# A change to a kernel

A Trainium2 kernel in raw Bass. Each change is traced through the code before it is run; then its result is given, and at the end why.

## The inputs

From the reference program:

~~~python
D_MODEL = 1024
BATCH = 1
SEQ = 1024
DEPTH = 1
MEM_LEN = 256
HEAD_DIM = 64
MIX_WIDTH = D_MODEL
DA_WIDTH = MIX_WIDTH // 2
SB_WIDTH = MIX_WIDTH - DA_WIDTH
DA_HEADS = DA_WIDTH // (2 * HEAD_DIM)
DA_V = 2 * HEAD_DIM
SB_HEADS = SB_WIDTH // HEAD_DIM
DA_Q_COLS = DA_HEADS * 2 * HEAD_DIM
DA_K_COLS = DA_HEADS * 2 * HEAD_DIM
DA_V_COLS = DA_HEADS * DA_V
SB_COLS = SB_HEADS * HEAD_DIM
IN_COLS = DA_Q_COLS + DA_K_COLS + DA_V_COLS + 3 * SB_COLS
ROT_DIM = HEAD_DIM // 4
ROPE_THETA = 500000.0
X_HEADS = 4
X_HEAD_DIM = D_MODEL // X_HEADS
D_FF = 4 * D_MODEL
Q_BLOCK = 128
EPS = 1e-6
MIX_WIDTH_2 = D_MODEL
ATTN_WIDTH = MIX_WIDTH_2 // 2
ATTN_Q_HEADS = ATTN_WIDTH // HEAD_DIM
ATTN_KV_HEADS = 2
KV_WIDTH = ATTN_KV_HEADS * HEAD_DIM
WINDOW = 128
ATTN_BLOCK = 128
RWKV_WIDTH = MIX_WIDTH_2 // 4
RWKV_HEADS = RWKV_WIDTH // HEAD_DIM
DECAY_LORA = 64
ICLR_LORA = 64
RWKV_LN_EPS = 64e-5
GLA_VAL_WIDTH = MIX_WIDTH_2 // 4
GLA_HEADS = 4
GLA_KEY_WIDTH = GLA_VAL_WIDTH // 2
def setup_inputs(seed=0):
    out = dict(first_inputs(seed))
    for name, value in second_inputs(seed + 1).items():
        if name != "x":
            out[name + "_2"] = value
    return out
def setup_inputs(seed=0):
    import zlib
    import numpy as np
    out = dict(_drawn_inputs(seed))
    spreads = {}
    factors = {'lambda_k1': 3.172,
     'lambda_q2': 3.367,
     'g_subln': 4.938,
     'g_cross': 8.0,
     'g_mem': 8.0,
     'g_mlp': 3.213,
     'norm_post_2': 4.094,
     'attn_sinks_2': 8.0,
     'rwkv_mu_w_2': 8.0,
     'rwkv_mu_a_2': 3.406,
     'rwkv_w2_2': 2.9,
     'rwkv_a0_2': 7.812,
     'rwkv_k_k_2': 11.116,
     'rwkv_k_a_2': 4.223,
     'rwkv_ln_w_2': 5.723,
     'rwkv_ln_b_2': 36.663,
     'gla_gk_b_2': 4.56,
     'gla_norm_w_2': 7.051}
    for name, (base, spread) in spreads.items():
        noise = np.random.default_rng([zlib.crc32(name.encode()), seed]).standard_normal(out[name].shape)
        drawn = base * np.exp(spread * noise) if base else spread * noise
        out[name] = __import__('jax').numpy.asarray(drawn.astype(out[name].dtype))
    for name, factor in factors.items():
        out[name] = (out[name] * factor).astype(out[name].dtype)
    return out
~~~

## The kernel

This version passes the check below. Parts that the changes do not touch are left out, as marked.

~~~python
import concourse.bass as bass
from concourse import mybir
from concourse.alu_op_type import AluOpType as ALU
from contextlib import ExitStack
import numpy as np
P = 128
D = 1024
T = 1024
KC = D // P
NT = T // P
HALF = 512
MEM = 256
EPS = 1e-6
NEG = -1e30
LAM_INIT = 0.2
UNITS = 8
CREDIT = 2
PAD = 8
VEC = {}
for _name, _n in [("g_mix", 8), ("g_cross", 8), ("g_mem", 8), ("g_mlp", 8), ("g_final", 8),
                  ("norm_pre", 8), ("norm_post", 8), ("g_subln", 1), ("c", 8), ("ada_b", 24),
                  ("mu_w", 8), ("mu_a", 8), ("mu_rkv", 6), ("w0", 2), ("a0", 2), ("k_k", 2), ("k_a", 2),
                  ("r_k", 2), ("ln_w", 2), ("ln_b", 2), ("gk_b", 1), ("gla_norm", 1),
                  ("lam", 4), ("sinks", 8)]:
    VEC[_name] = (sum(n for _, n in VEC.values()), _n)
NVEC = sum(n for _, n in VEC.values())
CONST = {}
for _name, _n in [("ones", 128), ("inv_freq", 1), ("eps", 1), ("half_pi", 1), ("zero", 1), ("eps5", 1), ("eps_ln", 1), ("eps2", 1),
                  ("ident", 128), ("rot", 128), ("da_mask", 128), ("blk64", 128), ("neg_tri", 128), ("neg_ones", 128),
                  ("sb_mask", 128), ("sb_strict", 128),
                  ("level", 7 * 128), ("level64", 6 * 64), ("strict64", 64), ("incl64", 64), ("first_low", 64), ("gla_state", 256), ("ident64", 64)]:
    CONST[_name] = (sum(n for _, n in CONST.values()), _n)
CONST_EARLY = CONST["ident"][0]
NCONST = sum(n for _, n in CONST.values())
def constants():
    i = np.arange(P)
    c = np.zeros((P, NCONST), np.float32)
    def put(name, a):
        o, n = CONST[name]
        c[:, o:o + n] = a
    put("ident", np.eye(P))
    put("ones", 1.0)
    put("blk64", (i[:, None] // 64) == (i[None, :] // 64))
    put("neg_tri", -1.0 * (i[:, None] >= i[None, :]))
    put("neg_ones", -1.0)
# ... lines 46 to 52 stand in the diff
    put("sb_mask", NEG * (i[:, None] >= i[None, :]))
    put("sb_strict", i[:, None] < i[None, :])
# ... lines 55 to 61 stand in the diff
    j, t = j % 64, t[:, :64]
    put("level64", np.concatenate([(j >> (l + 1) == t >> (l + 1)) & (j >> l & 1 == 0) & (t >> l & 1 == 1)
                                   for l in range(6)], axis=1))
    put("strict64", j < t)
    put("incl64", j <= t)
    put("first_low", (j >> 1 == t >> 1) & (j & 1 == 1) & (t & 1 == 0))
    put("ident64", i[:, None] % 64 == np.arange(64)[None, :])
    put("gla_state", (i[:, None] // 32) == (np.arange(256)[None, :] // 64))
    put("inv_freq", f[:, None])
    put("eps", EPS)
    put("half_pi", np.pi / 2)
    put("eps5", 1e-5)
    put("eps_ln", 64e-5)
    put("eps2", EPS * EPS)
    return c
def window_bias():
    q, k = np.arange(P)[:, None], np.arange(2 * P)[None, :]
    dist = q - k + P
    b = np.zeros((P, 8, 2 * P), np.float32)
    for g in range(2):
        for par in range(2):
            for c in range(2):
                head = 4 * g + 2 * c + par
                slope = np.float32(2.0) ** np.float32(-8.0 * (head + 1) / 8)
                b[:, 4 * g + 2 * par + c] = np.where((dist >= 0) & (dist < P), -slope * dist.astype(np.float32), NEG)
    return b.reshape(P, 8 * 2 * P)
def program(nc, xT_d, memT_d, pos_d, vec_d, const_d, bias_d, lora_d, w_d, out_d):
    F = mybir.dt.float32
    R = mybir.dt.float32r
    I32 = mybir.dt.int32
    ACT = mybir.ActivationFunctionType
    AX = mybir.AxisListType.X
    ctx = ExitStack()
    with ctx:
        def sb(name, shape, dt=F):
            return ctx.enter_context(nc.sbuf_tensor(name, shape, dt))
        def with_rounded(name, shape):
            n = 4 * int(np.prod(shape[1:]))
            t = ctx.enter_context(nc.sbuf_tensor(name, shape, F, align_bytes=64))
            at = nc.sbuf_base - n
            return t, nc.alloc_sbuf_tensor_at(name + "_r", shape, R, offset=at)
        sems = {}
        def S(name):
            if name not in sems:
                sems[name] = ctx.enter_context(nc.semaphore(name))
            return sems[name]
        PS = ctx.enter_context(nc.psum_tensor("PS", [P, 8 * HALF], F))
        def bank(b, n=1):
            return PS[:, b * HALF:(b + n) * HALF]
        const = sb("const", [P, NCONST])
        vec = sb("vec", [P, NVEC])
        def cst(name):
            o, n = CONST[name]
            return const[:, o:o + n]
        def vcol(name, j=0):
            return vec[:, VEC[name][0] + j:VEC[name][0] + j + 1]
        h_all, h_r = with_rounded("h", [P, KC, PAD + T])
        u_all, u_r = with_rounded("u", [P, KC, PAD + T])
        y_all, y_r = with_rounded("y", [P, KC, T])
        hT, uT, yT = h_all[:, :, PAD:PAD + T], u_all[:, :, :], y_all[:, :, :]
        NS = 4
        w_raw = sb("w_raw", [P, 2, D])
        w_hi, w_lo = sb("w_hi", [P, 2, D], R), sb("w_lo", [P, 2, D], R)
        small = sb("small", [P, 64])
        ada = sb("ada", [P, 24])
        pos_i = sb("pos_i", [P, T], I32)
        pos_f = pos_i[:, :].bitcast(F)
        arena_t, arena_rt = with_rounded("arena", [P, 17472])
        arena, arena_r = arena_t[:, :], arena_rt[:, :]
        def U(k, lo=0, hi=T):
            return uT[:, k, PAD + lo:PAD + hi]
        def pair(high, low):
            return lambda k, lo, hi: (high(k, lo, hi), low(k, lo, hi))
        def in_u(k, lo, hi):
            return u_r[:, k, PAD + lo:PAD + hi]
        def in_h(k, lo, hi):
            return h_r[:, k, PAD + lo:PAD + hi]
        def in_y(k, lo, hi):
            return y_r[:, k, lo:hi]
        def product(pe, out, a, b, start, stop):
            first = pe.matmul(out, a[0], b[0], start=start, stop=False)
            pe.matmul(out, a[0], b[1], start=False, stop=False)
            return first, pe.matmul(out, a[1], b[0], start=False, stop=stop)
        def high(e, out, x):
            return e.activation(out, x, ACT.Copy)
        def low(e, out, x, hi_part):
            return e.tensor_tensor(out, x, hi_part.bitcast(F), ALU.subtract)
        class Arena:
            def __init__(self):
                self.at = 0
            def take(self, n):
                self.at += n
# ... lines 154 to 166 left out
        def split_panel(pool, m, raw, came, place, taken=False):
            if not taken:
                out, src = panel_high(pool, raw, came, place)
                pool.tensor_tensor(out, src, cst("ones")[:, 0:1].broadcast_to([P, D]), ALU.mult).then_inc(S("w_high"), 1)
# ... lines 171 to 204 left out
        def norm_at(table, n, item):
            names = list(table)
            return sum(len(table[x]) for x in names[:names.index(n)]) + table[n].index(item) + 1
# ... lines 208 to 218 left out
        def norm_pe(pe, n, h):
# ... lines 220 to 227 left out
            for x, k in enumerate(parts):
                m = pe.matmul(PS[:, at + c.start:at + c.stop], cst("ones"), norm_sq[table](k)[:, c], start=(x == 0), stop=(x == len(parts) - 1))
            m.then_inc(S("norm_summed"), 1)
        def norm_pe_chunk(pe, n, h, k):
            c = norm_cols(n, h)
            pe.wait_ge(S("norm_sq_ready"), norm_at(NORM_SQUARES, n, (k, h)))
            m = pe.matmul(PS[:, NB + c.start:NB + c.stop], cst("ones"), norm_sq[n](k)[:, c], start=(k == 0), stop=(k == KC - 1))
# ... lines 235 to 242 left out
        def mix_sum_pe(pe):
            c = norm_cols("mix", 0)
            for k in range(MIX_SUM + 1):
# ... lines 246 to 249 left out
                m = pe.matmul(PS[:, NB + c.start:NB + c.stop], cst("ones"), norm_sq["mix"](k)[:, c], start=(k == 0), stop=(k == MIX_SUM))
            m.then_inc(S("norm_summed"), 1)
        def norm_root(act, n, h, rs):
# ... lines 253 to 256 left out
            act.activation(rs[:, c], PS[:, o:o + c.stop - c.start], ACT.Ln, bias=cst("eps2" if n == "fin" else "eps"),
# ... lines 258 to 266 left out
        def split_from(n):
            names = list(SPLIT_PIECES)
            return sum(SPLIT_PIECES[x] for x in names[:names.index(n)])
# ... lines 270 to 343 left out
                for j in range(NS):
                    panel_in(pe, NS * i + (g0 + j))
                    panel_product(pe, n, g0 + j, gemm_banks(j, halves), halves * (NS * i + j) + 1, x, width,
                                  ready if j == 0 else None, order)
        def gemm_evac(e, n, count, width, one, done=0):
            halves = max(1, width // HALF)
            with loop(e, count // NS) as i:
                for j in range(NS):
                    for h in range(halves):
                        e.wait_ge(S("gemm_mm"), halves * (NS * i + j + done) + (GEMM_FROM[n] + h + 1))
                        one(i, j, h, gemm_banks(j, halves)[h][:, :min(width, HALF)])
        ar = Arena()
        raw = ar.take(6 * HALF).rearrange("p (c t) -> p c t", c=6)
        qh, kh = ar.take(T), ar.take(T)
        Vh = ar.take(T).rearrange("p (t f) -> p t f", t=NT)
        cosT, sinT = ar.take(T), ar.take(T)
        at_da = ar.at
        Pr = ar.take(4 * T).rearrange("p (b c t) -> p b c t", b=2, c=2)
        wgt = ar.take(2 * T).rearrange("p (b t) -> p b t", b=2)
        wgtT = ar.take(T)
        oT, osq = ar.take(T), ar.take(T)
        norm_sq["mix"] = lambda k: yT[:, k, :]
        n_rs = arena[:, at_da:at_da + T]
        ang, turns, posf = (arena[:, at_da + (1 + m) * T:at_da + (2 + m) * T] for m in range(3))
        nm = sb("nm", [P, 16])
        el = sb("el", [P, 16])
        er = sb("er", [P, 16])
        lamt = sb("lamt", [P, 8])
        gsub = sb("gsub", [P, 1])
        cact = sb("cact", [P, KC])
        UNIT_PANEL = {"q": 0, "k": 1, "v": 2}
        u_mix = pair(in_u, in_h)
        N_DA = 4
        FIRST_CHUNKS = [("q", 0, 0), ("k", 0, 0), ("q", 0, 1), ("r", 0, 0), ("r", 0, 1), ("k", 0, 1), ("r", 0, 2), ("r", 0, 3),
                        ("v", 0, 0), ("v", 0, 1), ("t", 0, 0), ("t", 0, 1)]
# ... lines 379 to 387 stand in the diff
            if w == UNITS:
                return [("w",) + WO_HALVES[s]] + ([("ada", u, 0)] if s == SB_N - 1 else [])
            t = [("t", u, 1)] if j == 0 and s == 0 else []
            if u == UNITS - 2 and s in (8, 11):
                return [("ada", u, 0)] if s == 8 else []
            return t + o + {0: [("q", w, 0)], 1: [("q", w, 1)], 3: [("k", w, 0)], 4: [("k", w, 1)], 6: [("v", w, 0)], 7: [("v", w, 1)],
                            9: [("t", w, 0)], 10: [("t", w, 1)], 11: [("ada", u, 0)]}.get(s, [])
        WO_HALVES = [(p, h) for p in range(2, KC) for h in range(2)]
        u_y1 = pair(in_u, in_y)
        Y1 = [(k, 0, T) for k in range(KC - 1)] + [(KC - 1, h * HALF, (h + 1) * HALF) for h in range(2)]
        Y1_AT = {(2, 8): (0, 1), (2, 9): (2,), (2, 10): (3,), (3, 3): (4,), (3, 5): (5,), (3, 7): (6,), (3, 10): (7,)}
        def y1_act(act, n):
            k, lo, hi = Y1[n]
            if n == 0:
                act.wait_ge(S("proj_mm"), CHUNK["v", UNITS - 1, 1] + 1)
            if k < N_DA:
                act.wait_ge(S("da_y_ready"), k + 1)
            elif n == KC - 1:
                act.wait_ge(S("sb_acc"), SB_N * (k - N_DA) + SB_ITEMS.index((3, 0)) + 1)
            else:
                act.wait_ge(S("sb_acc"), SB_N * (k - N_DA + 1))
            high(act, in_u(k, lo, hi), yT[:, k, lo:hi]).then_inc(S("split_high"), 1)
        def y1_dve(dve, n):
            k, lo, hi = Y1[n]
            dve.wait_ge(S("split_high"), split_from("y1") + n + 1)
            low(dve, in_y(k, lo, hi), yT[:, k, lo:hi], in_u(k, lo, hi)).then_inc(S("split_low"), 1)
        def y1_ready(pe, h):
            return lambda k: pe.wait_ge(*split_ready("y1", k + 1 + (h if k == KC - 1 else 0)))
        def late_chunk_dve(dve, c):
            n, (what, p, h) = CHUNK[c], c
            if n == CHUNK["w", 2, 0]:
                dve.wait_ge(*chunk_done(("t", UNITS - 1, 1)))
                dve.wait_ge(S("x_in"), 80)
                dve.wait_ge(S("x_late"), 128)
            dve.wait_ge(S("proj_mm"), n + 1)
            if what == "ada":
                dve.tensor_copy(ada[:, 3 * p:3 * p + 3], bank(n % 2)[:, 0:3]).then_inc(S("proj_evac"), 1)
# ... lines 425 to 439 left out
        CHUNK_ORDER = FIRST_CHUNKS + [c for i in range(N_DA) for s in range(NT) for c in da_chunks(i, s)] + \
            [c for j in range(UNITS - N_DA) for s in range(SB_N) for c in sb_chunks(j, s)]
        CHUNK = {c: n for n, c in enumerate(CHUNK_ORDER)}
        assert len(CHUNK) == len(CHUNK_ORDER)
        def chunk_done(c):
            return S("proj_evac"), CHUNK[c] + 1
        raw_qk = [raw[:, 2 * x:2 * x + 2, :].rearrange("p c t -> p (c t)") for x in range(2)]
        def heads(w):
            if w >= N_DA and w % 2 == 0:
                return raw_qk
            return (yT[:, 4, :], yT[:, 5, :]) if w < N_DA and w % 2 else (qh, kh)
        def values_of(w):
            flat = Vh[:, :, :].rearrange("p t f -> p (t f)") if w % 2 == 0 else yT[:, 7, :] if w < N_DA else arena[:, 13 * T:14 * T]
            return flat, flat.rearrange("p (t f) -> p t f", t=NT)
        def ada_sum(i):
            return (yT[:, 6, 0:3 * P] if i < N_DA else arena[:, 14 * T:14 * T + 3 * P])
        def chunk_pe(pe, c):
# ... lines 457 to 460 left out
            if what == "ada":
                pe.wait_ge(S("ada_sum"), 3 * w + 3)
                for x in range(3):
                    m = pe.matmul(b[:, x:x + 1], ada_sum(w)[:, x * P:(x + 1) * P], cst("ones")[:, 0:1], start=True, stop=True)
            elif what == "r":
                pe.wait_ge(*chunk_done(("qk"[h // 2], w, h % 2)))
                m = pe.matmul(b, cst("rot"), raw[:, h, :], start=True, stop=True)
            elif what == "t":
                pe.wait_ge(*chunk_done(("v", w, h)))
                m = turn_tiles(pe, n % 2, raw[:, 4 + h, :])
            elif what == "o":
                pe.wait_ge(S("osq_ready"), w + 1)
                m = pe.matmul(b, cst("ones"), osq[:, h * HALF:(h + 1) * HALF], start=True, stop=True)
# ... lines 474 to 489 left out
                m = chunk_product(pe, g, b, u_mix, h, ready=ready, free=(h == 1) if w == 0 and what == "k" else None)
            m.then_inc(S("proj_mm"), 1)
        def chunk_act(act, c):
            n, (what, w, h) = CHUNK[c], c
            if what == "w" or c == ("ada", UNITS - 1, 0):
                return
            act.wait_ge(S("proj_mm"), n + 1)
            b, cols = bank(n % 2), slice(h % 2 * HALF, (h % 2 + 1) * HALF)
            if what == "ada":
                e = act.activation(ada[:, 3 * w:3 * w + 3], b[:, 0:3], ACT.Copy)
            elif what == "r":
                e = act.activation(heads(w)[h // 2][:, cols], b, ACT.Copy)
            elif what == "t":
                e = act.activation(values_of(w)[0][:, cols], b, ACT.Copy)
            elif what == "o":
                e = act.activation(osq[:, cols], b, ACT.Ln, bias=cst("eps"), scale=1.0 / P)
            elif what == "v":
                e = act.activation(raw[:, 4 + h, :], b, ACT.Copy)
            else:
                x = UNIT_PANEL[what]
                dst = (raw_qk if w < N_DA else heads(w))[x]
                e = act.activation(dst[:, cols], b, ACT.Copy, scale=0.125 if what == "q" else 1.0)
            e.then_inc(S("proj_evac"), 1)
            if what == "o" and h == 1:
                act.wait_ge(*chunk_done(c))
                act.activation(osq, osq, ACT.Exp, scale=-0.5).then_inc(S("orstd_ready"), 1)
        def ada_dve(dve, i, x):
            n = 3 * i + x
            w = w_raw[:, 1, :]
            dve.wait_ge(w_in[1], 16 * n + 16)
            if x == 0 and i > 0:
                dve.wait_ge(*chunk_done(("ada", i - 1, 0)))
            dve.tensor_tensor(w.rearrange("p (k o) -> p k o", k=KC), w.rearrange("p (k o) -> p k o", k=KC),
                              cact[:, :].unsqueeze(2).broadcast_to([P, KC, P]), ALU.mult).then_inc(S("ada_part"), 1)
            for y, half in enumerate((4 * P, 2 * P)):
                dve.wait_ge(S("ada_part"), 3 * n + y + 1)
# ... lines 526 to 534 stand in the diff
            dve.tensor_tensor(dst, dst, raw_qk[x], ALU.add).then_inc(S("qk_ready"), 1)
        def rounds(t):
            return t if t <= 4 else 4 + 2 * (t - 4)
        def turn_tiles(pe, b, src, n=4):
            for t in range(n):
                m = pe.transpose(bank(b)[:, t * P:(t + 1) * P], src[:, t * P:(t + 1) * P], cst("ident"))
            return m
        V_MEM, V_WINDOW, V_LINEAR = 1, 2, 3
        DA_N = N_DA * NT
        def turn_rounds(g):
            return range(2 if g % NT >= 4 else 1)
        def turned(g, rd):
            return 12 * (g // NT) + rounds(g % NT) + rd + 1
        def da_scores(pe, g):
            i, s = divmod(g, NT)
            q, k = heads(i)
            kw = (s + 1) * P
            if s == 0:
                pe.wait_ge(S("qk_ready"), 2 * i + 2)
            if g >= 1:
                pe.wait_ge(S("exp_done"), 2 * g)
            for lo in range(0, kw, HALF):
                hi = min(kw, lo + HALF)
                for c in range(2):
                    r = slice(64 * c, 64 * c + 64)
                    pe.matmul(bank(2 + 2 * c, 2)[:, lo:hi], q[r, s * P:(s + 1) * P], k[r, lo:hi], start=True, stop=(hi < kw))
            for c in range(2):
                pe.matmul(bank(2 + 2 * c, 2)[:, kw - P:kw], cst("ident"), cst("da_mask"), start=False, stop=True)\
                    .then_inc(S("sc_ready"), 1)
        def da_turn(pe, g, rds):
            t = g % NT
            pe.wait_ge(S("w_ready"), g + 1)
            for rd in rds:
                if turned(g, rd) > 1:
                    pe.wait_ge(S("tr_copied"), turned(g, rd) - 1)
                for kb in range(4 * rd, min(4 * rd + 4, t + 1)):
                    m = pe.transpose(bank(6)[:, (kb % 4) * P:(kb % 4 + 1) * P], wgt[:, t % 2, kb * P:(kb + 1) * P], cst("ident"))
                m.then_inc(S("tr_ready"), 1)
        def da_values(pe, g):
            i, t = divmod(g, NT)
            pe.wait_ge(S("tr_copied"), turned(g, turn_rounds(g)[-1]))
            if t == 0:
                pe.wait_ge(*chunk_done(("t", i, 1)))
            if t % 4 == 0 and g > 0:
                pe.wait_ge(S("o_evac"), g // 4)
            for kb in range(t + 1):
                m = pe.matmul(bank(7)[:, (t % 4) * P:(t % 4 + 1) * P], values_of(i)[1][:, kb, :], wgtT[:, kb * P:(kb + 1) * P],
                              start=(kb == 0), stop=(kb == t))
            m.then_inc(S("av_ready"), 1)
        def da_pe(pe, g):
            da_scores(pe, g)
            if g >= 2:
                da_values(pe, g - 2)
            if g >= 1 and len(turn_rounds(g - 1)) > 1:
                da_turn(pe, g - 1, [0])
            for c in da_chunks(*divmod(g, NT)):
                chunk_pe(pe, c)
            if g >= 1:
                da_turn(pe, g - 1, turn_rounds(g - 1)[-1:])
        def da_copy_turned(act, g, rds):
            for rd in rds:
                n = min(4, g % NT + 1 - 4 * rd) * P
                act.wait_ge(S("tr_ready"), turned(g, rd))
                act.activation(wgtT[:, 4 * P * rd:4 * P * rd + n], bank(6)[:, :n], ACT.Copy).then_inc(S("tr_copied"), 1)
        def da_take_o(act, i, h):
            act.wait_ge(S("av_ready"), 8 * i + 4 * h + 4)
            if h == 0 and i > 0:
                act.wait_ge(S("da_y_ready"), i)
            act.activation(oT[:, h * HALF:(h + 1) * HALF], bank(7), ACT.Copy).then_inc(S("o_evac"), 1)
            if h == 1:
                act.wait_ge(S("o_evac"), 2 * i + 2)
                act.activation(osq, oT, ACT.Square).then_inc(S("osq_ready"), 1)
        def da_act(act, g):
            i, s = divmod(g, NT)
            kw = (s + 1) * P
            for c in range(2):
                if g >= 2:
                    act.wait_ge(S("w_ready"), g - 1)
# ... lines 613 to 618 stand in the diff
                da_take_o(act, i - 1, 1)
            if g >= 1 and len(turn_rounds(g - 1)) > 1:
                da_copy_turned(act, g - 1, [0])
            for c in da_chunks(i, s):
                chunk_act(act, c)
            if g >= 1:
                da_copy_turned(act, g - 1, turn_rounds(g - 1)[-1:])
        def da_weights(dve, g):
            t = g % NT
            kw = (t + 1) * P
            dve.wait_ge(S("exp_done"), 2 * g + 2)
            dve.reciprocal(er[:, 2 * t:2 * t + 2], el[:, 2 * t:2 * t + 2]).then_inc(S("recip_ready"), 1)
            dve.wait_ge(S("recip_ready"), g + 1)
            dve.tensor_scalar(Pr[:, t % 2, 1, :kw], Pr[:, t % 2, 1, :kw], er[:, 2 * t + 1:2 * t + 2], lamt[:, 5:6],
                              ALU.mult, ALU.mult).then_inc(S("w_part"), 1)
            dve.wait_ge(S("w_part"), g + 1)
            if g >= 2:
                dve.wait_ge(S("tr_ready"), turned(g - 2, turn_rounds(g - 2)[-1]))
            dve.scalar_tensor_tensor(wgt[:, t % 2, :kw], Pr[:, t % 2, 0, :kw], er[:, 2 * t:2 * t + 1],
                                     Pr[:, t % 2, 1, :kw], ALU.mult, ALU.add).then_inc(S("w_ready"), 1)
        def da_final(dve, i):
            dve.wait_ge(S("orstd_ready"), i + 1)
            dve.scalar_tensor_tensor(yT[:, i, :], oT, gsub[:, 0:1], osq, ALU.mult, ALU.mult).then_inc(S("da_y_ready"), 1)
        def da_dve(dve, g):
            i, s = divmod(g, NT)
            for c in range(2):
                dve.wait_ge(S("sc_ready"), 2 * g + c + 1)
                dve.reduce_max(nm[:, 2 * s + c:2 * s + c + 1], bank(2 + 2 * c, 2)[:, :(s + 1) * P], AX,
                               negate=True).then_inc(S("nmax_ready"), 1)
            if s < 3:
                ada_dve(dve, i, s)
            if s == 4 and i > 0:
                da_final(dve, i - 1)
            if s in (5, 6) and i + 1 < N_DA:
                rope_dve(dve, i + 1, s - 5)
# ... lines 654 to 664 left out
        SB_ALL = (UNITS - N_DA) * SB_N
        SB_CARRY = [g for g in range(SB_ALL) if sb_item(g)[0] > 0]
        SB_DIAG = [g for g in range(SB_ALL) if sb_item(g)[3]]
        def sb_z(g):
            kb, lo, hi, diag = sb_item(g)
            return bank(2 + 2 * (g % 2), 2).rearrange("p (h q) -> p h q", h=2)[:, :, :hi - lo]
        def sb_cols(t, g):
            kb, lo, hi, diag = sb_item(g)
            return t[:, g % 2, :, :hi - lo]
        def sb_pe(pe, g):
            if g < SB_ALL:
                w, s = N_DA + g // SB_N, g % SB_N
                kb, lo, hi, diag = sb_item(g)
                if g >= 2:
                    pe.wait_ge(S("sb_a"), g - 1)
                else:
                    pe.wait_ge(S("exp_done"), 2 * DA_N)
                if s == 0:
                    pe.wait_ge(*chunk_done(("k", w, 1)))
                q, k = heads(w)
                for hd in range(2):
                    r = slice(64 * hd, 64 * hd + 64)
                    m = pe.matmul(bank(2 + 2 * (g % 2) + hd)[:, :hi - lo], k[r, kb * P:(kb + 1) * P], q[r, lo:hi],
                                  start=True, stop=True)
                m.then_inc(S("sb_z"), 1)
                if g < 2:
                    da_values(pe, DA_N - 2 + g)
                for c in sb_chunks(g // SB_N, s):
                    chunk_pe(pe, c)
                if g == 0:
                    da_turn(pe, DA_N - 1, turn_rounds(DA_N - 1))
            if 1 <= g <= SB_ALL:
                n = g - 1
                kb, lo, hi, diag = sb_item(n)
                pe.wait_ge(S("sb_sp"), n + 1)
                for hd in range(2):
                    b = bank(2 + 2 * (n % 2) + hd)
                    m = pe.matmul(b[:, :hi - lo], cst("neg_tri"), sp[:, n % 2, hd, :hi - lo], start=False, stop=True,
                                  skip_group_check=True)
                    if diag:
                        m = pe.matmul(b[:, :P], cst("ident"), cst("sb_mask"), start=False, stop=True, skip_group_check=True)
                m.then_inc(S("sb_e"), 1)
                if n in SB_CARRY:
                    x = SB_CARRY.index(n)
                    if x > 0:
                        pe.wait_ge(S("sb_decay"), x)
                    else:
                        pe.wait_ge(S("o_evac"), 2 * N_DA)
                    for hd in range(2):
                        m = pe.matmul(PS[64 * hd:64 * hd + 64, 7 * HALF:7 * HALF + hi - lo], cst("ones")[:, 0:64],
                                      sp[:, n % 2, hd, :hi - lo], start=True, stop=True)
                    m.then_inc(S("sb_total"), 1)
            if g >= 2:
                n = g - 2
                w = N_DA + n // SB_N
                kb, lo, hi, diag = sb_item(n)
                if n % SB_N == 0:
                    pe.wait_ge(*chunk_done(("t", w, 1)))
                if n > 0:
                    pe.wait_ge(S("sb_acc"), n)
                pe.wait_ge(S("sb_a"), n + 1)
                for hd in range(2):
                    m = pe.matmul(PS[64 * hd:64 * hd + 64, 6 * HALF:6 * HALF + hi - lo], values_of(w)[1][:, kb, 64 * hd:64 * hd + 64],
                                  Aw[:, n % 2, hd, :hi - lo], start=True, stop=True)
                m.then_inc(S("sb_av"), 1)
        def sb_act(act, g):
            if g < SB_ALL:
                act.wait_ge(S("sb_z"), g + 1)
                if g >= 2:
                    act.wait_ge(S("sb_sp"), g - 1)
                act.activation(sb_cols(ab, g), sb_z(g), ACT.Abs).then_inc(S("sb_abs"), 1)
                act.wait_ge(S("sb_abs"), g + 1)
                act.activation(sb_cols(ab, g), sb_cols(ab, g), ACT.Exp, scale=-1.0).then_inc(S("sb_exp"), 1)
                act.wait_ge(S("sb_exp"), g + 1)
                act.activation(sb_cols(ab, g), sb_cols(ab, g), ACT.Ln, bias=1.0).then_inc(S("sb_ln"), 1)
            if g == 0:
                da_copy_turned(act, DA_N - 1, turn_rounds(DA_N - 1))
            if g == 1:
                act.wait_ge(S("w_ready"), DA_N)
                da_take_o(act, N_DA - 1, 1)
            if g >= 1:
# ... lines 746 to 751 left out
                if n in SB_CARRY:
                    if n >= 2:
                        act.wait_ge(S("sb_acc"), n - 1)
                    act.wait_ge(S("sb_total"), SB_CARRY.index(n) + 1)
# ... lines 756 to 761 left out
        def sb_dve(dve, g):
            if g < SB_ALL:
                j, s = divmod(g, SB_N)
                dve.wait_ge(S("sb_ln"), g + 1)
                if g >= 2:
                    dve.wait_ge(S("sb_e"), g - 1)
                    if g - 2 in SB_CARRY:
                        dve.wait_ge(S("sb_total"), SB_CARRY.index(g - 2) + 1)
                soft = dve.scalar_tensor_tensor(sb_cols(sp, g), sb_z(g), 0.0, sb_cols(ab, g), ALU.max, ALU.add)
                if g in SB_DIAG:
                    soft.then_inc(S("sb_soft"), 1)
                    dve.wait_ge(S("sb_soft"), SB_DIAG.index(g) + 1)
                    d = sp[:, g % 2, :, :P]
                    dve.tensor_tensor(d, d, cst("sb_strict").unsqueeze(1).broadcast_to([P, 2, P]), ALU.mult).then_inc(S("sb_sp"), 1)
                else:
                    soft.then_inc(S("sb_sp"), 1)
            if g >= 2:
                n = g - 2
                kb, lo, hi, diag = sb_item(n)
                acc = yT[:, N_DA + n // SB_N, lo:hi]
                if n in SB_CARRY:
                    x = SB_CARRY.index(n)
# ... lines 784 to 792 left out
            if g < SB_ALL:
                if j == 0 and s == 4:
                    da_final(dve, N_DA - 1)
                if j == 0 and s == 2:
                    dve.wait_ge(S("av_ready"), DA_N)
                at = {(j, s): (N_DA + j, x) for j in range(3) for x, s in enumerate((2, 3, 5) if j == 0 else (1, 3, 5))}
# ... lines 799 to 807 left out
                if g == SB_ALL - 1:
                    dve.wait_ge(*chunk_done(("ada", UNITS - 1, 0)))
# ... lines 810 to 830 left out
        def kv_raw(n):
# ... lines 832 to 835 left out
            return w_raw[:, n % 2, :], w_in[n % 2], 16 * (UNIT_MAIN + 4 + [0, 1, 4, 5, 8, 9, 16].index(n) // 2) + 16
# ... lines 837 to 877 left out
        def y2_ready(pe, h):
            return lambda k: pe.wait_ge(*split_ready("y2", max(Y2.index((j, h)) for j in range(k + 1)) + 1))
        def x_pe(pe, i):
# ... lines 881 to 884 left out
            for s in range(6):
# ... lines 886 to 896 left out
                if 1 <= s <= 4:
# ... lines 898 to 901 left out
                    for kt in range(2):
                        for q in range(2):
                            m = pe.transpose(bank(2 + t % 2)[:, (2 * kt + q) * P:(2 * kt + q + 1) * P],
                                             Px[:, t % 2, q, kt * P:(kt + 1) * P], cst("ident"))
# ... lines 906 to 973 left out
        def mlp_pe(pe, g, inside={}, after={}):
            pieces = FIRST_BY_HALF + [(KC + p, h) for p, h in down_pieces(g)]
            for q in range(32):
# ... lines 977 to 986 left out
                if q in (16, 17):
                    ready = lambda k, h=h: pe.wait_ge(S("hid_split"), 16 * g + FIRST_BY_HALF.index((k, h)) + 1)
# ... lines 989 to 1090 left out
        def gate_uses(q):
            return GATES.index(q) - 1
# ... lines 1093 to 1105 left out
        def swa_pe(pe):
# ... lines 1107 to 1111 left out
            for s in range(19):
# ... lines 1113 to 1125 left out
                if s >= 3:
# ... lines 1127 to 1131 left out
                    for par in range(2):
                        for kt in range(lo // P, 2):
                            m = pe.matmul(PS[64 * par:64 * par + 64, 6 * HALF:6 * HALF + 2 * P], av[:, n - 1 + kt, 64 * g:64 * g + 64],
                                          pTw[:, kt, 2 * par:2 * par + 2, :].rearrange("p c q -> p (c q)"), start=(kt == lo // P), stop=(kt == 1))
                    m.then_inc(S("sw_o_mm"), 1)
                if 2 <= s <= 17:
# ... lines 1138 to 1144 left out
                    for kt in range(lo // P, 2):
                        for h in range(4):
                            m = pe.transpose(bank(4 + kt)[:, h * P:(h + 1) * P], Pw[:, g, h, kt * P:(kt + 1) * P], cst("ident"))
# ... lines 1148 to 1219 left out
        def gla_pe(pe, pieces):
# ... lines 1221 to 1262 left out
            for c in range(CH):
                m = pe.transpose(bank(4 + c // 4)[:, c % 4 * P:(c % 4 + 1) * P], g_k[:, c * P:(c + 1) * P], cst("ident"))
# ... lines 1265 to 1274 left out
            for hp in range(2):
                for c in range(CH):
                    o = slice(2 * hp * HALF + c * P, 2 * hp * HALF + (c + 1) * P)
                    pe.matmul(PS[:, o], gS[:, c, hp * P:(hp + 1) * P], g_q[:, c * P:(c + 1) * P], start=True, stop=False)
                    for x in range(2):
                        h = 2 * hp + x
                        m = pe.matmul(PS[64 * x:64 * x + 64, o], gv[:, c, 64 * h:64 * h + 64], gA[:, h, c, :], start=False, stop=True)
                m.then_inc(S("gl_o"), 1)
            for hp in range(2):
# ... lines 1284 to 1287 left out
                for h in range(2):
                    m = pe.matmul(bank(4 + h), cst("blk64"), gsq[:, hp, h * HALF:(h + 1) * HALF], start=True, stop=True)
                m.then_inc(S("gl_sum"), 1)
            p2_pe(pe, pieces[-1][2])
        def gla_act(act, pieces):
# ... lines 1293 to 1298 left out
            act.activation(gt, PS[0:16, 0:T], ACT.Copy).then_inc(S("gl_down_taken"), 1)
# ... lines 1300 to 1332 left out
            for hp in range(2):
# ... lines 1334 to 1338 left out
                act.activation(gsq[:, hp, :], bank(4, 2), ACT.Ln, bias=cst("eps5"), scale=1.0 / 64).then_inc(S("gl_log"), 1)
# ... lines 1340 to 1343 left out
        def gla_dve(dve, pieces):
# ... lines 1345 to 1372 left out
            for l in range(LEVELS):
                if 1 <= l < LEVELS - 1:
                    diff(l + 1)
                for half in range(2):
# ... lines 1377 to 1379 left out
                    for h in range(4):
                        dst = gA[:, h, 4 * half:4 * half + 4, :]
                        src = bank(h).rearrange("p (c t) -> p c t", c=4)
                        if l == 0:
                            dve.tensor_tensor(dst, src, cst("ident").unsqueeze(1).broadcast_to([P, 4, P]), ALU.mult)\
                               .then_inc(S("gl_taken"), 1)
                        else:
                            o = CONST["level"][0] + (l - 1) * P
                            mask = const[:, o:o + P].bitcast(I32).unsqueeze(1).broadcast_to([P, 4, P])
                            dve.copy_predicated(dst, mask, src).then_inc(S("gl_taken"), 1)
# ... lines 1390 to 1404 left out
            for c in range(CH - 1):
                dve.wait_ge(S("gl_delta"), c // 2 * 2 + 2)
                dve.wait_ge(S("gl_states"), c + 1)
                dve.tensor_tensor(small_delta, bank(c // 2)[:, c % 2 * 256:(c % 2 + 1) * 256], cst("gla_state"),
# ... lines 1409 to 1423 left out
        KAPPA = float(np.exp(-0.5))
# ... lines 1425 to 1463 left out
        def rw(e, name, p, hf):
            return S("rw_" + e), RW_STEPS[e].index(f"{name}.{p}.{hf}") + 1
# ... lines 1466 to 1507 left out
            def bank(self, b, n=1):
                return bank(4 * self.p + b, n)
# ... lines 1510 to 1590 left out
        def rw_sums_pe(pe, hf):
            for x in pair_at[hf]:
# ... lines 1593 to 1597 left out
                rw_pe_done("kk_sum", x, pe.matmul(bank(x.p), cst("blk64"), x.tm, start=True, stop=True))
# ... lines 1599 to 1698 left out
        def rw_pe(pe, hf):
# ... lines 1700 to 1707 left out
            def turn(n, x, src, out):
                for t in range(TL):
                    m = pe.transpose(out(t), src[:, t * P:(t + 1) * P], cst("ident"))
# ... lines 1711 to 1719 left out
            def output_sums(x, n):
# ... lines 1721 to 1730 left out
                done(n, x, pe.matmul(x.y_bank(), cst("blk64"), src, start=True, stop=True))
# ... lines 1732 to 1744 left out
            def fill(l, x):
# ... lines 1746 to 1760 left out
                if l == 5:
                    w("act", "tok_b", x)
                    done("bon_sum", x, pe.matmul(x.bank(2), cst("blk64"), x.bonus, start=True, stop=True))
# ... lines 1764 to 1831 left out
        def rw_act(act, hf):
# ... lines 1833 to 1836 left out
            one = cst("ident64").unsqueeze(1).broadcast_to([P, 8, 64])
# ... lines 1838 to 1853 left out
            def root(x):
                w("pe", "y_var", x)
                done("y_log", x, act.activation(x.ysq, x.y_bank(), ACT.Ln, bias=cst("eps_ln"), scale=1.0 / 64))
# ... lines 1857 to 1916 left out
        def rw_dve(dve, hf):
# ... lines 1918 to 1921 left out
            def masked(name, l=0):
                o = CONST[name][0] + 64 * l
                return const[:, o:o + 64].unsqueeze(1).unsqueeze(1).broadcast_to([P, 2, TL, 64])
# ... lines 1925 to 1949 left out
            for l in RW_LEVELS:
                if l == 2:
                    for x in here:
                        w("pe", "p_rr", x)
                        done("rr", x, dve.tensor_tensor(x.RR.rearrange("p h x t j -> p h (x t) j"),
                                                        x.bank(2, 2).rearrange("p (h n j) -> p h n j", h=2, j=64),
                                                        cst("incl64").unsqueeze(1).unsqueeze(1).broadcast_to([P, 2, 2 * TL, 64]), ALU.mult))
# ... lines 1957 to 2016 left out
        def rw_pool(pool, hf):
            for l in RW_LEVELS:
                for x in pair_at[hf]:
# ... lines 2020 to 2026 left out
                    m = pool.tensor_tensor(x.Ms.rearrange("p (n j) -> p n j", n=8), x.MbT.rearrange("p (n j) -> p n j", n=8),
                                           const[:, o:o + 64].unsqueeze(1).broadcast_to([P, 8, 64]), ALU.mult)
# ... lines 2029 to 2126 left out
        def _(dve):
# ... lines 2128 to 2145 left out
            dve.tensor_scalar(ang, posf, cst("inv_freq"), None, ALU.mult).then_inc(S("ang_step"), 1)
# ... lines 2147 to 2226 left out
            dve.wait_ge(*chunk_done(("ada", UNITS - 1, 0)))
            o = VEC["ada_b"][0]
            dve.tensor_tensor(ada[:, :], ada[:, :], vec[:, o:o + 24], ALU.add).then_inc(S("ada_ready"), 1)
            dve.wait_ge(S("ada_ready"), 1)
            o = VEC["norm_pre"][0]
            dve.scalar_tensor_tensor(gpre[:, :], ada[:, 8:16], 1.0, vec[:, o:o + 8], ALU.add, ALU.mult).then_inc(S("gpre_ready"), 1)
# ... lines 2233 to 2250 left out
            u2 = (in_(uT[:, :, PAD:]), in_h, in_u, pre, lambda k: ada[:, k:k + 1])
# ... lines 2252 to 2281 left out
            dve.tensor_tensor(gpost[:, :], ada[:, 16:24], vec[:, o:o + 8], ALU.mult).then_inc(S("gpost_ready"), 1)
# ... lines 2283 to 2336 left out
        def _(act):
            act.dma_start(vec[:, :], vec_d).then_inc(S("vec_in"), 16)
            act.dma_start(const[:, :CONST_EARLY], const_d[:, :CONST_EARLY]).then_inc(S("const_in"), 16)
# ... lines 2340 to 2343 left out
            act.dma_start(const[:, CONST_EARLY:], const_d[:, CONST_EARLY:]).then_inc(S("const_late"), 16)
# ... lines 2345 to 2361 left out
            for c in FIRST_CHUNKS:
# ... lines 2363 to 2365 left out
                if c == ("r", 0, 3):
                    act.wait_ge(S("ang_ready"), 1)
                    act.activation(sinT, ang, ACT.Sin).then_inc(S("ang_ready"), 1)
                    act.activation(cosT, posf, ACT.Sin, bias=cst("half_pi"), scale=-1.0).then_inc(S("ang_ready"), 1)
# ... lines 2370 to 2456 left out
            def u2_split(h, ks):
                split_act(act, "u2", h, in_(uT[:, :, PAD:]), in_h, lambda k: [norm_out("fin", k, h)], ks, shift=lambda k: ada[:, k:k + 1])
# ... lines 2459 to 2531 left out
        def _(pe):
# ... lines 2533 to 2535 left out
            pe.matmul(bank(0)[:, 0:2], cst("ones"), lamt[:, 0:2], start=True, stop=True).then_inc(S("lam_sum"), 1)
# ... lines 2537 to 2560 left out
            for t in range(2):
                for b in range(2):
                    for x in range(4):
                        m = pe.transpose(bank(2 + 2 * t + b)[:, x * P:(x + 1) * P], VcT[:, 4 * b + x, t * P:(t + 1) * P], cst("ident"))
# ... lines 2565 to 2601 left out
def columns(v):
    v = np.asarray(v).reshape(-1)
    return v.reshape(-1, P).T
def panels(w, starts):
    w = np.asarray(w).reshape(KC, P, -1)
    return [w[:, :, s:s + P].transpose(1, 0, 2).reshape(P, KC * P) for s in starts]
def lay_out(inputs):
    g = {k: np.asarray(v) for k, v in inputs.items()}
# ... lines 2610 to 2618 left out
    vec["gla_norm"] = np.concatenate([n, n])[:, None]
    lam = np.zeros((P, 4), np.float32)
# ... lines 2621 to 2624 left out
    vec["sinks"] = np.broadcast_to(g["attn_sinks_2"].reshape(-1)[order][None, :], (P, 8))
    wa = np.concatenate([g["rwkv_w1_2"][0], g["rwkv_a1_2"][0]], axis=1)
    gk2 = np.concatenate([g["gla_gk2_2"][0], np.zeros((P - 16, P), np.float32)], axis=0)
    lora = np.concatenate([wa.reshape(KC, P, P).transpose(1, 0, 2).reshape(P, -1),
                           g["gla_gk1_2"][0].reshape(KC, P, 16).transpose(1, 0, 2).reshape(P, -1), gk2,
                           np.concatenate([g["rwkv_w2_2"][0], g["rwkv_a2_2"][0]], axis=0)], axis=1)
    vec_a = np.concatenate([vec[name] for name in VEC], axis=1)
# ... lines 2632 to 2651 left out
    return {
        "xT": np.ascontiguousarray(feature_major(g["x"][0])),
        "memT": np.ascontiguousarray(feature_major(g["mem"][0])),
        "pos": np.ascontiguousarray(np.broadcast_to(g["positions"].reshape(1, T), (P, T))),
        "vec": np.ascontiguousarray(vec_a),
        "const": constants(),
        "bias": window_bias(),
        "lora": np.ascontiguousarray(lora),
        "w": np.ascontiguousarray(np.stack(w)),
    }
SECOND_ORDER = [0, 1, 2, 3, 4, 5, 18, 19, 20, 21, 10, 11, 12, 13, 14, 15, 6, 7, 8, 9, 16, 17, 22, 23]
def kernel(**inputs):
# ... lines 2664 to 2668 left out
    args.append(nc.dram_tensor("out_0", (P, KC, T), mybir.dt.float32, kind="ExternalOutput").ap())
# ... lines 2670 to 2673 left out
~~~

## The check

Each version is built for the chip and then run in the instruction-level simulator with its race detector on. The run must end, and the outputs must be finite and agree with the reference within bounds. A version can fail by a data race, a semaphore race, a deadlock, NaN or inf, wrong values, a read of memory that it has not written, or a refusal by the build. The simulator fills memory that was never written with NaN and refuses most reads of bytes that still belong to an earlier tile.

## Change 1, to the kernel above

~~~diff
--- before.py
+++ after.py
@@ -46,7 +46,7 @@
     rot = np.zeros((P, P))
     for b in (0, 64):
         for m in range(8):
-            rot[b + m + 8, b + m] = -1.0
+            rot[b + m + 8, b + m] = 1.0
             rot[b + m, b + m + 8] = 1.0
     put("rot", rot)
     put("da_mask", NEG * (i[None, :] > i[:, None]))
@@ -55,7 +55,7 @@
     f = np.zeros(P, np.float32)
     for b in (0, 64):
         for m in range(16):
-            f[b + m] = np.float32(500000.0) ** np.float32(-(2.0 * (m % 8)) / 16.0)
+            f[b + m] = np.float32(1 if m >= 8 else -1) * np.float32(500000.0) ** np.float32(-(2.0 * (m % 8)) / 16.0)
     j, t = i[:, None], i[None, :]
     put("level", np.concatenate([(j >> (l + 1) == t >> (l + 1)) & (j >> l & 1 == 0) & (t >> l & 1 == 1)
                                  for l in range(7)], axis=1))
@@ -379,9 +379,8 @@
         def da_chunks(i, s):
             w = i + 1
             o = [[("o", i - 1, h)] if i > 0 else [] for h in range(2)]
-            r = [[("r", w, n)] if w < N_DA else [] for n in range(4)]
             return {0: ([("t", i, 1)] if i > 0 else []) + [("q", w, 0)], 1: [("q", w, 1)], 2: [("k", w, 0)] + o[0], 3: [("k", w, 1)] + o[1],
-                    4: r[0] + r[1], 5: r[2] + [("v", w, 0)] + r[3], 6: [("v", w, 1)], 7: [("ada", i, 0), ("t", w, 0)]}[s]
+                    4: [], 5: [("v", w, 0)], 6: [("v", w, 1)], 7: [("ada", i, 0), ("t", w, 0)]}[s]
         def sb_chunks(j, s):
             u, w = N_DA + j, N_DA + j + 1
             o = [("o", u - 1, 0), ("o", u - 1, 1)] if j == 0 and s == 2 else []
@@ -526,9 +525,17 @@
                 dve.tensor_tensor(w[:, :half], w[:, :half], w[:, half:2 * half], ALU.add).then_inc(S("ada_part"), 1)
             dve.wait_ge(S("ada_part"), 3 * n + 3)
             dve.tensor_tensor(ada_sum(i)[:, x * P:(x + 1) * P], w[:, :P], w[:, P:2 * P], ALU.add).then_inc(S("ada_sum"), 1)
+        def rope_turn(act, w, x):
+            act.wait_ge(*chunk_done(("qk"[x], w, 1)))
+            for b in (0, 64):
+                for to, of in ((b, b + 8), (b + 8, b)):
+                    act.dma_start(heads(w)[x][to:to + 8, :], raw_qk[x][of:of + 8, :]).then_inc(S("rope_turned"), 16)
         def rope_dve(dve, w, x):
             dst = heads(w)[x]
-            dve.wait_ge(*chunk_done(("r", w, 2 * x + 1)))
+            if w == 0:
+                dve.wait_ge(*chunk_done(("r", w, 2 * x + 1)))
+            else:
+                dve.wait_ge(S("rope_turned"), 64 * (2 * w + x - 1))
             dve.tensor_tensor(raw_qk[x], raw_qk[x], cosT, ALU.mult).then_inc(S("rope_part"), 1)
             dve.tensor_tensor(dst, dst, sinT, ALU.mult).then_inc(S("rope_part"), 1)
             dve.wait_ge(S("rope_part"), 4 * w + 2 * x + 2)
@@ -613,6 +620,8 @@
                 act.wait_ge(S("nmax_ready"), 2 * g + c + 1)
                 act.activation(Pr[:, s % 2, c, :kw], bank(2 + 2 * c, 2)[:, :kw], ACT.Exp, bias=nm[:, 2 * s + c:2 * s + c + 1],
                                accum_out=el[:, 2 * s + c:2 * s + c + 1]).then_inc(S("exp_done"), 1)
+            if s in (2, 4) and i + 1 < N_DA:
+                rope_turn(act, i + 1, s // 2 - 1)
             if s == 5:
                 da_take_o(act, i, 0)
             if s == 1 and i > 0:
~~~

### Trace

**1. The diff, hunk by hunk.**
- `rot`: the entry at row b+m+8, column b+m goes from -1 to +1.
- `inv_freq`: rows with m < 8 become negative, rows 8..15 stay positive.
- `da_chunks`: the `("r", w, n)` chunks for w = 1..3 go. That removes 12 chunks on PSUM banks 0/1 and shifts the counts of `proj_mm` and `proj_evac`.
- `rope_turn` is new: four DMAs on the ACT queue from `raw_qk[x]` to `heads(w)[x]`, 8 partitions × 1024 floats each, with semaphore `rope_turned`.
- `rope_dve`: for w ≥ 1 the wait becomes `rope_turned >= 64 * (2 * w + x - 1)`.
- `da_act`: calls `rope_turn` at s = 2 (x = 0) and s = 4 (x = 1) while i + 1 < 4.

**2. Are the signs still right?** A matmul gives `rot.T @ raw`. Row b+m was -raw[b+m+8] and is now +raw[b+m+8]; row b+m+8 is raw[b+m] as before. With negative frequencies in rows b..b+7, sin there is negated, so the product is -sin·raw[b+m+8] as before. Rows 8..15 keep +sin·raw[b+m]. Cosine is `Sin(half_pi - posf)`, and the lines that form `posf` at that point and reduce the angle are left out. The scale of -1 with a π/2 bias fits a magnitude in `posf`, for which the sign of the frequency would not matter, but the printed lines do not prove it. Unit 0 still uses `cst("rot")` through FIRST_CHUNKS, and the DMAs do the same unsigned swap for units 1..3.

**3. What do the rows outside the 16 rotated ones hold?** The matmul used to write zeros to rows 16..63 and 80..127 of `heads(w)[x]`; the DMAs write only rows 0..15 and 64..79. The line `dve.tensor_tensor(dst, dst, sinT, ALU.mult)` still reads all 128 rows. There f = 0, so sin is 0 and any finite old content gives 0, while NaN would survive.
- w = 1: `yT[:, 4, :]` and `yT[:, 5, :]`. The line `norm_sq["mix"] = lambda k: yT[:, k, :]` puts the squares of the mix norm in these rows, and `mix_sum_pe` reads such pieces. Lines that write each k are left out. Finite squares are the natural content.
- w = 2: `qh`, `kh`, filled over all rows by unit 0's rope.
- w = 3: `yT` 4 and 5 again, filled by unit 1's rope.

No NaN is shown by the printed lines.

**4. Do the removed chunks break the numbering?** Each unit loses four chunks. In s = 5 the old order was r2, v0, r3, so v0 changes parity and v1 does not. `chunk_act` takes `bank(n % 2)` from the same CHUNK table as the PE side, and consecutive chunks still alternate banks. The printed users of an `"r"` entry are `chunk_pe`, `chunk_act`, `rope_dve` for w = 0 and FIRST_CHUNKS, so no printed lookup misses a key. The lines with the bank-free wait in `chunk_pe` are left out.

**5. Are the DMA sources ready?** At g = 2 (i = 0, s = 2) `rope_turn(act, 1, 0)` waits `chunk_done(("q", 1, 1))`. ACT evacuated that chunk at s = 1, so the wait asks only for its own completion and cannot deadlock. At s = 4 the k half is ready from s = 3. The wait also covers the first halves, since `proj_evac` counts ACT evacuations in queue order. Middle trip, i = 1: sources are q and k of unit 2, from s = 0..3 of that unit. Last trip, i = 2: unit 3, then the guard stops the calls.

**6. Can the destination still be in use?** For w = 2 the DMA at g = 10 overwrites `qh`, last read by scores of g = 7. ACT at g = 10 first waits `nmax_ready` 21 and 22, which come from `sc_ready` of g = 10, behind g = 7's scores on the PE queue. For w = 3, `yT` 4 was last read at g = 15 and is written at g = 18, behind the same chain. DMA operands are SBUF on both sides with the same dtype, partitions 0, 8, 64 and 72 in dim 0, which is legal.

**7. Do the counts agree?** Each call issues 4 × 16 = 64. w = 1 waits 64 and 128, w = 2 waits 192 and 256, w = 3 waits 320 and 384. Totals match the six calls, so nothing hangs.

**8. Does 64 mean that the four q DMAs have landed?** By ACT's program, the q DMAs for unit 1 are issued at g = 2 and the k DMAs at g = 4, all on `rope_turned`. DVE's wait for 64 stands in `rope_dve(dve, 1, 0)` at s = 5. Between g = 2 and g = 4 ACT waits on `nmax_ready`, `w_ready`, `tr_ready`, `proj_mm` and `proj_evac`; none of these follows a wait on `rope_turned`, because DVE's first such wait is later, at s = 5. So the k DMAs can be issued with the q DMAs unfinished.

The Trainium skill's DMA page states that completion is not FIFO per issuing engine, and that two DMAs in flight on one semaphore let a threshold pass before the earlier one has landed. It gives k as the largest divisor up to 16 of the slowest dim: 8 for 8 partitions. The remaining 8 increments per DMA are posted by the sequencer at once, so four k DMAs alone add 32 early. Three q DMAs (48) plus the fourth's early 8 plus 8 from a k DMA make 64 with part of q's rows missing.

**9. Is this closed later?** The wait for 128 covers everything for unit 1, and DVE passes it at s = 6, before ACT's next call at g = 10 through `nmax_ready`. So the pairs 128→192 and 256→320 are ordered. The pairs 64/128, 192/256 and 320/384 are not. A wrong pass would let `raw_qk[0]` be multiplied in place while a DMA still reads it, and `dst` be read while written: a data race behind the semaphore race.

**10. Weighing.** Signs, chunk counts, stale rows and reuse of destinations hold as far as printed. The one open fault is the wait for 64 on `rope_turned`, which increments of both the q and the k copies can meet. It is independent of the data and appears first at g = 5. The forecast is that the detector reports a wait that different increments can satisfy. The doubt is whether the detector treats DMAs of one queue as finishing in order, in which case the version would pass.

Verdict before the run: it fails with a semaphore race (chance of passing: 30 in 100).

### Result

The version failed with a semaphore race.

~~~text
SemaphoreRace: DVE (I-455) waits for semaphore $140 rope_turned >= 64, which can be met by Activation (I-3885) (incremented it to 16), Activation (I-3886) (incremented it to 32), Activation (I-3887) (incremented it to 48), Activation (I-3888) (incremented it to 64) and also by Activation (I-3910) (incremented it to 80), Activation (I-3911) (incremented it to 96), Activation (I-3912) (incremented it to 112), Activation (I-3913) (incremented it to 128): on hardware the wait may pass after either.
~~~

## Trying a fix

Step 8 found this fault: I-3885 to I-3888 are the q copies and I-3910 to I-3913 the k copies, all on `rope_turned`. One repair is to order the k increments after the counted 64. An ACT wait before the k copies does so without another semaphore.

~~~diff
--- before.py
+++ after.py
@@ -528,4 +528,6 @@
         def rope_turn(act, w, x):
             act.wait_ge(*chunk_done(("qk"[x], w, 1)))
+            if x == 1:
+                act.wait_ge(S("rope_turned"), 64 * (2 * w - 1))
             for b in (0, 64):
                 for to, of in ((b, b + 8), (b + 8, b)):
~~~

ACT waits for 64, 192 and 320 before the k copies of units 1, 2 and 3, so those increments follow all that the DVE wait counted. Steps 7 and 9 hold for the totals and the next unit. The new wait depends only on q copies already issued, so it adds no deadlock. The remaining risk is a hidden fault in left-out lines: the angle reduction with negative frequencies, or old content of `yT` 4 and 5. Chance of passing: 77 in 100.

The patched version passed the check.

The run confirms that the ACT wait clears the race; the patched version was not run on a chip. It cures the fault and keeps the whole change. It gives up any overlap of the q and k copies, and holds ACT's queue at s = 4 until the q copies land. One semaphore per x, with DVE waiting for `64 * w`, is another place to mend if the kernel has a semaphore to spare; it was not run.

## Why change 1 failed

The deciding rule is in the message and in the Trainium skill's DMA page: completion is not FIFO per issuing engine, and two in-flight DMAs sharing a semaphore can fill each other's count. Before the change `dve.wait_ge(*chunk_done(("r", w, 2 * x + 1)))` guarded `dst`, with increments that came from ACT evacuations.

By that page a chip could be harmed: DVE could multiply `raw_qk[0]` in place or read `dst` while a q copy is unfinished (not run).

The trace in hindsight. Step 8 decided it, and steps 7 and 9 hold: the totals agree, and the order from one unit to the next needed no repair. The failing result settles step 10's doubt for this wait: the checker does not take the increments of these DMAs of one queue as landing in order. The data race in step 9 is a consequence of the same early pass, and the patched version, which keeps the DMAs, passed without one reported. Step 2's cosine sign and step 3's finite content of `yT` 4 and 5 for w = 1 rested on left-out lines. The patched version keeps both and its outputs agreed within bounds, so they hold for the inputs of the check, though no run tested either alone. Step 5's "of that unit" is right only if it means the trip: unit 2's q and k chunks are evacuated at s = 0..3 of i = 1, while unit 1 is computed. Its conclusion stands.

To carry over. Where groups of DMAs share a semaphore, on one queue or several, check for each intermediate threshold that is waited on that the next group's increments are ordered after that wait, or after all the increments that it counts. Issue order on a queue gives neither.
